# A change to a kernel

A Trainium2 kernel in raw Bass. Each change is traced through the code before it is run; then its result is given, and at the end why.

## The inputs

From the reference program:

~~~python
D_MODEL = 2048
BATCH = 1
SEQ = 256
DEPTH = 1
HEAD_DIM = 64
Q_BLOCK = 128
A_GROUPS = ((128, 1), (512, 4), (2048, 16))
A_HEADS_PER_GROUP = 4
A_HEADS = A_HEADS_PER_GROUP * len(A_GROUPS)
B_HEADS = 8
B_KV_HEADS = 2
B_WINDOW = 128
C_HEADS = 12
C_KV_HEADS = 2
CMP_BLOCK = 32
CMP_STRIDE = 16
CMP_HIDDEN = 256
SLC_BLOCK = 64
SLC_TOPK = 16
C_WINDOW = 512
N_BRANCHES = 3
D_FF = 5632
RMS_EPS = 1e-6
NEG_INF = -1e30
A_OUT = A_HEADS_PER_GROUP * HEAD_DIM
B_OUT = B_HEADS * HEAD_DIM
C_OUT = C_HEADS * HEAD_DIM
A_QKV_COLS = 3 * A_HEADS * HEAD_DIM
B_Q_COLS = B_HEADS * HEAD_DIM
B_KV_COLS = 2 * B_KV_HEADS * HEAD_DIM
C_Q_COLS = C_HEADS * HEAD_DIM
C_KV_COLS = 6 * C_KV_HEADS * HEAD_DIM
C_GATE_COLS = 3 * C_HEADS
GATE_COLS = N_BRANCHES * D_MODEL
IN_COLS = A_QKV_COLS + B_Q_COLS + B_KV_COLS + C_Q_COLS + C_KV_COLS + C_GATE_COLS + GATE_COLS
DEPTH_2 = 2
GRID_W = 64
D_MIX = D_MODEL
N_MIXERS = 4
D_GROUP = D_MIX // N_MIXERS
N_NA_HEADS = D_GROUP // HEAD_DIM
def setup_inputs(seed=0):
    out = dict(first_inputs(seed))
    for name, value in second_inputs(seed + 1).items():
        if name != "x":
            out[name + "_2"] = value
    return out
def setup_inputs(seed=0):
    import zlib
    import numpy as np
    out = dict(_drawn_inputs(seed))
    spreads = {}
    factors = {'qk_gain': 3.149,
     'sinks': 8.0,
     'cmp_pos': 8.0,
     'ffn2_norm': 2.83,
     'norm_g_2': 8.0,
     'b_ada_2': 7.006,
     'na_rel_bias_2': 8.0,
     'conv_b_2': 8.0,
     'conv_ln_g_2': 8.0,
     'conv_ln_b_2': 8.0,
     'final_g_2': 5.523}
    for name, (base, spread) in spreads.items():
        noise = np.random.default_rng([zlib.crc32(name.encode()), seed]).standard_normal(out[name].shape)
        drawn = base * np.exp(spread * noise) if base else spread * noise
        out[name] = __import__('jax').numpy.asarray(drawn.astype(out[name].dtype))
    for name, factor in factors.items():
        out[name] = (out[name] * factor).astype(out[name].dtype)
    return out
~~~

## The kernel

This version passes the check below. Parts that the changes do not touch are left out, as marked.

~~~python
from contextlib import ExitStack
from math import prod
import numpy as np
import concourse.bass as bass
from concourse import mybir
F32 = mybir.dt.float32
F32R = mybir.dt.float32r
ALU = mybir.AluOpType
ACT = mybir.ActivationFunctionType
AXX = mybir.AxisListType.X
P = 128
S = 256
TT = S // P
D = 2048
DC = D // P
FF = 5632
FC = FF // P
DH = 64
EPS = 1e-6
W2 = 2 * P
KC = 4
SLAB = KC * W2
RING = 4
SPLIT_FFN, SPLIT_MIX = 4, 3
WN, WK = 512, 2
DOWN = FC // WK
NCMP, CMP_STRIDE, CMP_END = 15, 16, 31
TAPS = 31
SHIFT = 16
SQUARE = 32
GU_GROUPS, DOWN_GROUPS = FF // WN, D // WN
GU_SLABS = 16 * GU_GROUPS
FFN_SLABS, FFN_GROUPS = GU_SLABS + DOWN * DOWN_GROUPS, GU_GROUPS + DOWN_GROUPS
PROJ, GATES, BRANCH, OUTG = 18, 24, 24, D // WN
BR_SLABS = 4 + 8 + 16
MIX_SLABS = 4 * PROJ + 4 + 8 + 4 * GATES + BR_SLABS + 8 * OUTG
MIX_GROUPS = PROJ + 1 + GATES + BRANCH + OUTG
PIECE = 26
LAY_SLABS, LAY_GROUPS = 4 * PIECE + 4 + 8 * OUTG, PIECE + 4 + OUTG
S_F1, S_MIX = 0, FFN_SLABS
S_F2 = S_MIX + MIX_SLABS
S_LAY = [S_F2 + FFN_SLABS, S_F2 + FFN_SLABS + LAY_SLABS]
S_END = S_LAY[1] + LAY_SLABS
G_F1, G_MIX = 0, FFN_GROUPS
G_F2 = G_MIX + MIX_GROUPS
G_LAY = [G_F2 + FFN_GROUPS, G_F2 + FFN_GROUPS + LAY_GROUPS]
G_END = G_LAY[1] + LAY_GROUPS
X_READY = [G_F1, G_MIX, G_F2, G_LAY[0], G_LAY[1], G_END]
def bank_pairs():
    pairs = []
    for first, groups, ups in ((G_F1, FFN_GROUPS, GU_GROUPS), (G_MIX, MIX_GROUPS, 0), (G_F2, FFN_GROUPS, GU_GROUPS),
                               (G_LAY[0], LAY_GROUPS, 0), (G_LAY[1], LAY_GROUPS, 0)):
        start = 1 - pairs[-1] if pairs else 0
        pairs += [1 - start] * ups + [(start + i) % 2 for i in range(groups - ups)]
# ... lines 55 to 67 stand in the diff
def proj_at(p):
    return S_MIX + 4 * p + 2 * min(max(p - CMP_P0, 0), CMP_STEPS)
S_CG = proj_at(PROJ)
S_GATES = S_CG + 4
NORMED = {1: (0, 2, 0), 2: (2, 2, 0), 3: (4, 2, 0), 4: (6, 2, 1), 5: (8, 2, 1), 6: (10, 2, 1),
          10: (12, 2, 2), 11: (14, 2, 2), 12: (16, 1, 3), 13: (17, 2, 4), 14: (19, 2, 4), 15: (21, 2, 4),
          16: (23, 1, 5), 17: (24, 1, 5)}
VALUES = {7: (0, 2), 8: (2, 2), 9: (4, 2), 12: (6, 1), 16: (7, 1), 17: (8, 1)}
CMP_GROUP = 0
LAST_OF = ((0, 6, 9), (4, 12, 12), (12, 17, 17))
HEADS_AT = {6: 0, 10: 1, 14: 2, 18: 3, 22: 4}
A_COLS, B_Q, C_Q, C_KV = 2304, 2304, 3072, 3840
CGATE0, GATE0 = 4608, 4644
NEG = 1e33
def slopes(n):
    return [float(v) for v in np.float32(2.0) ** (np.float32(-8.0) * np.arange(1, n + 1, dtype=np.float32) / np.float32(n))]
SL_A, SL_B, SL_C = slopes(12), slopes(8), slopes(12)
HALF = S // 2 + 1
CONST, _at = {}, 0
for _name, _w in (("ident", P), ("ones", P), ("blocks", P), ("eps", 1),
                  ("dist", 5 * S), ("cdist", 2 * NCMP), ("cmask", 2 * NCMP),
                  ("cos", S), ("sin", S), ("dpos", 2 * S), ("dneg", 2 * S),
                  ("dft", 2 * P), ("dcos", 2 * HALF), ("dsin", 2 * HALF), ("wmask", DH)):
    CONST[_name] = (_at, _at + _w)
    _at += _w
CONST_COLS = _at
PIECES = (10, 11, 2, 3, 4, 6, 7, 8, 0, 1, 5, 9, 12)
OUT_ORDER = ((0, 0, 4), (1, 0, 4), (0, 4, 8), (1, 4, 8), (2, 0, 8), (3, 0, 8))
OUT_DONE = (12, 16, 24, 32)
GATE_AT = (5, 9, 21, 29)
BASE_END, MIX_END = CONST["eps"][1], CONST["cmask"][1]
def constant_table():
    c = np.zeros((P, CONST_COLS), np.float32)
    def put(name, value):
        a, b = CONST[name]
        c[:value.shape[0], a:b] = value
    p = np.arange(P)
    put("ident", np.eye(P))
    put("ones", np.ones((P, P)))
    put("blocks", (p[:, None] // DH == p[None, :] // DH).astype(float))
    put("eps", np.full((P, 1), EPS))
    t = np.arange(S)
    d = t[:, None] - t[None, :]
    def tiles(keep, dist=d):
        m = np.where(keep, dist, NEG)
        return m[P:, :]
    put("dist", np.concatenate([tiles((d >= 0) & (d <= 128)), tiles((d >= 0) & (d % 4 == 0)),
                                tiles((d >= 0) & (d % 16 == 0)), tiles((d >= 0) & (d <= 127)),
                                tiles(d >= 0)], axis=1))
    dc = t[:, None] - (CMP_STRIDE * np.arange(NCMP) + CMP_END)[None, :]
    put("cdist", np.concatenate([np.where(dc >= 0, dc, NEG)[:P], np.where(dc >= 0, dc, NEG)[P:]], 1))
    put("cmask", np.concatenate([(dc >= 0)[:P], (dc >= 0)[P:]], 1).astype(float))
    half = DH // 2
    inv = np.float32(10000.0) ** (-np.arange(half, dtype=np.float32) / np.float32(half))
    ang = (t.astype(np.float32)[:, None] * inv[None, :]).astype(np.float64)
    put("cos", np.cos(ang).T[p % half])
    put("sin", np.sin(ang).T[p % half] * np.where(p % DH < half, -1.0, 1.0)[:, None])
    dts = (t[None, :] - t[:, None]).astype(float)
    put("dpos", np.concatenate([np.maximum(dts, 0)[:P], np.maximum(dts, 0)[P:]], 1))
    put("dneg", np.concatenate([np.maximum(-dts, 0)[:P], np.maximum(-dts, 0)[P:]], 1))
    a = 2 * np.pi * np.outer(p, p) / P
    put("dft", np.concatenate([np.cos(a), np.sin(a)], 1))
    a = 2 * np.pi * (np.outer(t, t) % S) / S
    n = 1 / np.sqrt(S * P)
    put("dcos", np.concatenate([n * np.cos(a)[:P, :HALF], n * np.cos(a)[P:, :HALF]], 1))
    put("dsin", np.concatenate([-n * np.sin(a)[:P, :HALF], -n * np.sin(a)[P:, :HALF]], 1))
    col = p % DH
    start = np.clip(col - 8, 0, DH - 16)
    kc = np.arange(DH)
    put("wmask", np.where((kc[None] >= start[:, None]) & (kc[None] < start[:, None] + 16), 0.0, -1e30))
    return c
PARAM_TILES = [
    [("ffn1_norm", 16)],
    [("mix_norm", 16), ("ffn2_norm", 16), ("cmp_pos", 32), ("qk_gain", 6), ("norm_g_2", 32)],
    [("b_ada_2", 96), ("c_2", 16)],
    [("conv_w_2a", 124)], [("conv_w_2b", 124)],
    [("conv_b_2", 8), ("conv_ln_g_2", 8), ("conv_ln_b_2", 8)],
]
PCOL, _at = {}, 0
for _tile in PARAM_TILES:
# ... lines 148 to 153 left out
SILU = AT + 2 * FC * S
ADA_RING = SILU + 2 * WN
ADA_ACC = ADA_RING + 2 * SLAB
# ... lines 157 to 185 left out
UN = max(DIST + MIX_END - BASE_END, ADA_ACC + 2 * WN)
# ... lines 187 to 191 left out
assert YRS + S <= LATE_AT and FINAL_B + D <= CT and DIAG + 2 * WN <= UPAD
# ... lines 193 to 206 left out
def build(nc, a, out, const, marks, final):
    ctx = ExitStack()
    with ctx:
# ... lines 210 to 225 left out
        ssq = sb("ssq", [P, 2, TT, 4])
# ... lines 227 to 253 left out
        ada_split = over("ada_split", [P, 2, WN], F32R, u_at + ADA_ACC)
# ... lines 255 to 257 left out
        ps = ctx.enter_context(nc.psum_tensor("ps", [P, 8, 512], F32))
        def u(start, *shape):
            v = U[0:shape[0], start:start + prod(shape[1:])]
            if len(shape) == 3:
                v = v.rearrange("p (a b) -> p a b", a=shape[1])
            if len(shape) == 4:
                v = v.rearrange("p (a b c) -> p a b c", a=shape[1], b=shape[2])
            return v
# ... lines 266 to 301 left out
        ada_step, ada_load, ada_red = sem("ada_step"), sem("ada_load"), sem("ada_red")
        ada_split_done, ada_picked = sem("ada_split_done"), sem("ada_picked")
# ... lines 304 to 336 left out
        def wide_slabs(w, col, k0=0, k1=DC // WK):
            for k in range(k0, k1):
                n = len(slabs)
                wide.append(n)
                slabs.append([(stage_view(n, WK, WN), rows(w, k * WK, WK)[:, :, col:col + WN])])
        def ffn_slabs(w_gu, w_down):
            for j in range(GU_GROUPS):
                wide_slabs(w_gu, j * WN)
                wide_slabs(w_gu, FF + j * WN)
            for g in range(DOWN_GROUPS):
                wide_slabs(w_down, g * WN, 0, DOWN)
        def stream():
# ... lines 349 to 374 left out
            for p in range(OUTG):
                wide_slabs(a["w_out"][0], p * WN)
            ffn_slabs(a["ffn2_w_gu"][0], a["ffn2_w_down"][0])
            for l in range(2):
# ... lines 379 to 386 left out
                for p, q0, q1 in OUT_ORDER:
                    wide_slabs(a["w_out_2"][l], p * WN, q0, q1)
# ... lines 389 to 403 left out
        nth, nth_pool, nth_vec, slot, before, _user, _k = {}, {}, {}, {}, {}, {}, 0
# ... lines 405 to 433 left out
        def slab_part(n, which, width=SLAB):
# ... lines 435 to 549 left out
        def _(sp):
# ... lines 551 to 555 left out
            def load_ada(f, m):
# ... lines 557 to 561 left out
                sp.dma_start(u(ADA_RING, P, 2, WK, WN)[:, m % 2], w[:, k * WK:(k + 1) * WK, b * WN:(b + 1) * WN]
# ... lines 563 to 576 left out
            for b in range(4):
                cols = slice(b * WN, (b + 1) * WN)
# ... lines 579 to 622 left out
        def _(pool):
# ... lines 624 to 627 left out
            for n in range(S_END):
                if n == S_MIX + 8:
                    pool.wait_ge(slab_done, S_MIX)
                    pool.wait_ge(ada_red, ADA_GROUPS)
# ... lines 632 to 634 left out
                if n == S_LAY[0] + 3:
                    pool.wait_ge(slab_done, S_LAY[0])
                    pool.wait_ge(ada_red, 2 * ADA_GROUPS)
# ... lines 638 to 656 left out
        def _(pe):
# ... lines 658 to 722 left out
            def wide_passes(pair, n, stationary, first, last):
                w = [slab_part(n, i).rearrange("p (c w) -> p c w", c=WK) for i in range(2)]
                pe.wait_ge(hi_done, nth[n])
                for kk in range(WK):
# ... lines 727 to 731 left out
                for kk in range(WK):
                    for T in range(TT):
                        ins = mm(ps[:, 2 * pair + T, :], stationary(kk, 0)[:, T * P:(T + 1) * P], w[1][:, kk, :],
                                 start=False, stop=last and kk == WK - 1)
                ins.then_inc(slab_done, 1)
            def last_passes(pair, n, stationary, r):
                w = [slab_part(n, i).rearrange("p (c w) -> p c w", c=WK) for i in range(2)]
                pe.wait_ge(hi_done, nth[n])
                for T in range(TT):
                    for kk in range(WK):
# ... lines 742 to 745 left out
                    for kk in range(WK):
                        ins = mm(ps[:, 2 * pair + T, :], stationary(kk, 0)[:, T * P:(T + 1) * P], w[1][:, kk, :],
                                 start=False, stop=kk == WK - 1)
# ... lines 749 to 760 left out
            def turn(r, b, src, T):
                for c in range(4):
                    at = b * WN + c * P
# ... lines 764 to 772 left out
            def ada_reduce(f, b):
                if f + b == 0:
                    pe.wait_ge(*act_out.after("ones"))
                pe.wait_ge(ada_split_done, ADA_GROUPS * f + b + 1)
                if ADA_GROUPS * f + b > 0:
                    pe.wait_ge(ada_picked, ADA_GROUPS * f + b)
                for i in range(2):
                    last = mm(ps[:, 4, :], ones_r[:, :], ada_split[:, i, :], start=i == 0, stop=i == 1)
                last.then_inc(ada_red, 1)
            def ffn(f, s0, g0, r):
                def between(i):
                    for b in range(ADA_GROUPS):
                        if ADA_AT[8 * b + 7] + ADA_SUM == i:
                            ada_reduce(f, b)
                for j in range(GU_GROUPS):
                    for side in range(2):
# ... lines 789 to 792 left out
                        for q in range(8):
# ... lines 794 to 796 left out
                            wide_passes(PAIR[g0] if side else gate_acc(f), n, lambda kk, i, q=q: hx[:, i, WK * q + kk, :], q == 0, q == 7)
# ... lines 798 to 804 left out
                s1, g1 = s0 + GU_SLABS, g0 + GU_GROUPS
                for d in range(DOWN_GROUPS):
# ... lines 807 to 811 left out
                    for q in range(DOWN):
                        n = s1 + DOWN * d + q
                        if d == 0 and q == DOWN - 2:
                            pe.wait_ge(act_lo, GU_GROUPS * (f + 1))
                        act_ = lambda kk, i, q=q: ats[:, i, (WK * q + kk) * S:(WK * q + kk + 1) * S]
                        if (d, q) == (DOWN_GROUPS - 1, DOWN - 1):
                            last_passes(PAIR[g1 + d], n, act_, r + 1)
                        else:
                            wide_passes(PAIR[g1 + d], n, act_, q == 0, q == DOWN - 1)
# ... lines 821 to 1028 left out
            for p in range(OUTG):
                pe.wait_ge(evacuated, g + p - 1)
                for q in range(8):
                    if p == 0:
                        pe.wait_ge(*merged_ready.after(q))
                    merged_ = lambda kk, i, q=q: msp[:, i, WK * q + kk, :]
# ... lines 1035 to 1040 left out
            for l in range(2):
# ... lines 1042 to 1095 left out
                        last.then_inc(*pe_out.mark("fp", l, c))
                    if p == 21:
                        pe.wait_ge(*vec_out.after("ysum", l))
                        mm(ps[:, 1, 0:S], ones, yrs, start=True, stop=True).then_inc(*pe_out.mark("mean", l))
                    if p == 23:
                        pe.wait_ge(*vec_out.after("qsum", l))
                        mm(ps[:, 1, 0:S], ones, yrs, start=True, stop=True).then_inc(*pe_out.mark("var", l))
                g, n = g0 + PIECE, s0 + 4 * PIECE
                def head_norms():
                    for c in range(2):
                        pe.wait_ge(*act_out.after("rsq", l, c))
                        mm(ps[:, 6 + c, :], blocks, u(LSQ + 512 * c, P, 512), start=True, stop=True).then_inc(*pe_out.mark("rstat", l, c))
                def square_product(k, moving):
                    pe.wait_ge(*slab_loaded(n + k))
                    pe.wait_ge(evacuated, g + k - 1)
                    for c in range(2):
                        for j in range(4):
                            last = mm(acc(g + k)[:, c * S:(c + 1) * S], stage_view(n + k, KC, W2)[:, j, c * P:(c + 1) * P],
                                      moving[:, j, :], start=j == 0, stop=j == 3)
                    last.then_inc(slab_done, 1)
                pe.wait_ge(*vec_out.after("fy", l, 3))
                square_product(0, fx)
                head_norms()
                square_product(1, fx)
                pe.wait_ge(*act_out.after("csilu", l))
                square_product(2, cy)
                square_product(3, cy)
                g, n = g + 4, n + 4
                for p, q0, q1 in OUT_ORDER:
                    if q0 == 0:
                        pe.wait_ge(evacuated, g + p - 1)
                    for q in range(q0, q1):
                        if p == 0 and q in (0, 4, 6):
                            pe.wait_ge(*h_ready.after("cat", l, {0: 0, 4: 1, 6: 2}[q]))
                        cat = lambda kk, i, q=q: hx[:, i, WK * q + kk, :]
                        if (p, q) == (OUTG - 1, 7):
                            last_passes(PAIR[g + p], n, cat, 4 + l)
                        else:
                            wide_passes(PAIR[g + p], n, cat, q == 0, q == 7)
                        n += 1
                        if q == 3:
                            pe.wait_ge(*vec_out.after("diag", l, p))
                            if p > 1:
                                pe.wait_ge(*act_out.after("gate_b", l, p - 2))
                            mm(ps[:, 6 + p % 2, :], ones, u(DIAGS[p % 2], P, WN), start=True, stop=True
                               ).then_inc(*pe_out.mark("gate_b", l, p))
        @block.scalar
        def _(act):
            fn = nc.scalar.activation
            def chained(ins, *key):
                ins.then_inc(*act_out.mark(*key))
                act.wait_ge(*act_out.after(*key))
            act.dma_start(base[:, 0:P], const[:, 0:P]).then_inc(ident_in, 16)
            for b in range(4):
                cols = slice(b * WN, (b + 1) * WN)
                act.dma_start(x[:, 1, cols], a["x"][0, P:2 * P, cols]).then_inc(x_in[b], 16)
                if b == 0:
                    act.dma_start(rowbuf[0:16, 0, :], by_rows(a["ffn1_norm"][0])).then_inc(gain_in, 16)
            act.dma_start(base[:, P:BASE_END], const[:, P:BASE_END]).then_inc(const_in, 16)
            nc.scalar.preload_act_table_set("silu_and_others")
            cursor = [0]
            def rounded_part(n):
                return fn(slab_part(n, 0, size(n)), stage[:, n % RING, 0:size(n)], ACT.Copy)
            def round_upto(n):
                while cursor[0] <= min(n, len(slabs) - 1):
                    m = cursor[0]
                    if m not in plain:
                        act.wait_ge(*slab_loaded(m))
                        if before[m] is not None:
                            act.wait_ge(slab_done, before[m] + 1)
                        rounded_part(m).then_inc(hi_done, 1)
                    cursor[0] += 1
            square_n = [0]
            def squares(r, b):
                if b == 3:
                    nc.scalar.preload_act_table_set("sqrt_and_others")
                for T in range(TT):
                    if r > 0 and b == 3 and T == 0:
                        act.wait_ge(*x_half.after(r))
                    elif r > 0:
                        act.wait_ge(evacuated, X_READY[r] - 3 + b)
                    if square_n[0]:
                        act.wait_ge(*squared.after(square_n[0] - 1))
                    fn(ps[:, 5, :], x[:, T, b * WN:(b + 1) * WN], ACT.Square, accum_out=ssq[:, r % 2, T, b:b + 1]
                       ).then_inc(*squared.mark(square_n[0]))
                    square_n[0] += 1
            def rstd_of(r):
                act.wait_ge(*mean_done.after(r))
                fn(root[:, r % 2, :], meansq[:, r % 2, :], ACT.Sqrt, bias=eps, scale=1.0 / D).then_inc(*root_done.mark(r))
            def round_h(r, b, gain):
                act.wait_ge(*(block_turned if by_blocks(r, b) else turned).after(r, b))
                for c in range(4):
                    m = 4 * b + c
                    last = fn(hx[:, 0, m, :], turned_x(r, b, c), ACT.Identity, scale=gain[:, m:m + 1])
                    if c % 2:
                        last.then_inc(*rounded.mark(r, b, c // 2))
            def gain_h(r, b, gain, shift):
                act.wait_ge(*turned.after(r, b))
                if b > 1:
                    act.wait_ge(*h_ready.after(r, b - 2))
                for c in range(4):
                    m = 4 * b + c
                    last = fn(shifted(b)[:, c, :], turn_bank(r, b, c // 2)[:, c % 2, :], ACT.Identity, scale=gain[:, m:m + 1],
                              bias=shift[:, m:m + 1])
                    if c % 2:
                        last.then_inc(*gained.mark(r, b, c // 2))
            def silu(f, j, s0, r):
                act.wait_ge(slab_done, s0 + 16 * j + 8)
                act.wait_ge(*rstd_ready.after(r))
                if f + j > 0:
                    act.wait_ge(act_turned, GU_GROUPS * f + j)
                for T in range(TT):
                    last = fn(u(SILU, P, TT, WN)[:, T, :], ps[:, 2 * gate_acc(f) + T, :], ACT.Silu, scale=rstd[:, r, T:T + 1])
                last.then_inc(silu_done, 1)
            def round_act(f, j):
                act.wait_ge(act_turned, GU_GROUPS * f + j + 1)
                for k in range(2):
                    fn(ats[:, 0, (4 * j + 2 * k) * S:(4 * j + 2 * k + 2) * S], ps[:, 6 + k, :], ACT.Copy).then_inc(act_hi, 1)
            def late_params():
                act.wait_ge(small_in, SMALL)
                fn(lgt[:, 0, :], logit[:, :, :].rearrange("p a b -> p (a b)"), ACT.Abs).then_inc(*act_out.mark("labs"))
                act.wait_ge(*act_out.after("labs"))
                fn(lgt[:, 1, :], lgt[:, 0, :], ACT.Exp, scale=-1.0).then_inc(*act_out.mark("lexp"))
                act.wait_ge(*vec_out.after("par", 2))
                fn(cact[:, :], pcol("c_2", 0, DC), ACT.Silu).then_inc(*act_out.mark("cact"))
            def ffn_act(f, s0, g0, r):
                for j in range(GU_GROUPS):
                    for q in range(16):
                        round_upto(s0 + 16 * j + q)
                        if j > 0 and q == 10:
                            round_act(f, j - 1)
                        if (f, j) == (0, 0) and q in (4, 5):
                            act.wait_ge(*h_ready.after(0, 3))
                            squares(0, 2 * (q - 4))
                            squares(0, 2 * (q - 4) + 1)
                        if (f, j, q) == (1, 0, 5):
                            squares(2, 3)
                        if (f, j, q) == (1, 0, 7):
                            rstd_of(2)
                        if (f, j, q) == (0, 0, 8):
                            act.wait_ge(const_in, 16)
                            fn(ones_r[:, :], ones, ACT.Copy).then_inc(*act_out.mark("ones"))
                            rstd_of(0)
                        if q == 11:
                            silu(f, j, s0, r)
                        if (f, j, q) == (0, 0, 15):
                            late_params()
                for i in range(DOWN * DOWN_GROUPS):
                    round_upto(s0 + GU_SLABS + i)
                    if i == 10:
                        round_act(f, GU_GROUPS - 1)
                    if i >= DOWN and i % DOWN == 6:
                        squares(r + 1, i // DOWN - 1)
                    if f == 0 and i >= DOWN and i % DOWN == 10:
                        round_h(1, i // DOWN - 1, pcol("mix_norm", 0, DC))
            act.wait_ge(*vec_out.after("par", 0))
            for b in range(4):
                if b > 1:
                    round_upto(S_F1 + b)
                round_h(0, b, pcol("ffn1_norm", 0, DC))
                round_upto(S_F1 + b)
            ffn_act(0, S_F1, G_F1, 0)
            round_upto(S_MIX + 2)
            squares(1, 3)
            rstd_of(1)
            round_h(1, 3, pcol("mix_norm", 0, DC))
            for p in range(PROJ + 1):
                round_upto(proj_at(p + 1) + 2)
                if p < PROJ and p in NORMED:
# ... lines 1265 to 1269 left out
                    fn(u(SQ + (p % 2) * 512, P, n, S), qk[:, c0:c0 + n, :], ACT.Square).then_inc(*act_out.mark("psq", p))
# ... lines 1271 to 1301 left out
                if p == CMP_P0 + CMP_STEPS + 2:
                    act.wait_ge(*pe_out.after("kcvc"))
                    fn(vc[0:NCMP, :, :], ps[0:NCMP, 6, 128:256].rearrange("p (g d) -> p g d", g=2), ACT.Copy).then_inc(*act_out.mark("vc"))
                    fn(kcs[:, 0, :], ps[:, 6, 64:64 + NCMP], ACT.Square).then_inc(*act_out.mark("kcsq"))
            gg, sA = G_MIX + PROJ, S_GATES
            def exps(un):
                act.wait_ge(*biased.after(un["key"]))
                T = un["T"]
                for i, (col, n) in enumerate(un["softmax"]):
                    last = fn(un["E"][:, col:col + n], un["E"][:, col:col + n], ACT.Exp, bias=negmax[:, T, i:i + 1],
                              accum_out=den[:, T, i:i + 1])
# ... lines 1313 to 1364 left out
            for l in range(2):
# ... lines 1366 to 1374 left out
                for p in range(PIECE + 1):
# ... lines 1376 to 1383 left out
                    if 10 <= p < 18:
                        hh, e = p - 10, p % 2
                        act.wait_ge(*biased.after("na", l, hh))
                        for i in range(TT):
                            cols = na_e[:, e, i * S:(i + 1) * S]
                            last = fn(cols, cols, ACT.Exp, bias=negmax[:, e, i:i + 1], accum_out=den[:, e, i:i + 1])
# ... lines 1390 to 1412 left out
                    if p == 22:
                        act.wait_ge(*vec_out.after("centred", l))
                        fn(u(LSQ, P, 1024), u(CY, P, 1024), ACT.Square).then_inc(*act_out.mark("ysq", l))
# ... lines 1416 to 1429 left out
                for c in range(2):
                    fn(u(LSQ + 512 * c, P, 512), u(CT + (4 + 2 * c) * S, P, 512), ACT.Square).then_inc(*act_out.mark("rsq", l, c))
# ... lines 1432 to 1444 left out
                for i in range(8 * OUTG):
                    round_upto(n + min(i + 4, 8 * OUTG - 1))
                    for p in range(OUTG):
                        if i == GATE_AT[p]:
                            act.wait_ge(*pe_out.after("gate_b", l, p))
                            fn(u(GATE_B, P, D)[:, p * WN:(p + 1) * WN], ps[:, 6 + p % 2, :], ACT.Copy).then_inc(*act_out.mark("gate_b", l, p))
# ... lines 1451 to 1463 left out
        @block.vector
        def _(dve):
            v = nc.vector
            def chained(ins, *key):
                ins.then_inc(*vec_out.mark(*key))
                dve.wait_ge(*vec_out.after(*key))
            def mean(r):
                dve.wait_ge(*squared.after(8 * r + 7))
                v.reduce_sum(meansq[:, r % 2, :], ssq[:, r % 2, :, :], AXX).then_inc(*mean_done.mark(r))
            def rstd_of(r):
                first, step, half = newton[:, 0, :], newton[:, 1, :], newton[:, 2, :]
                dve.wait_ge(*mean_done.after(r))
                chained(v.tensor_scalar(half, meansq[:, r % 2, :], -0.5 / D, -0.5 * EPS, ALU.mult, ALU.add), "half", r)
                dve.wait_ge(*root_done.after(r))
                chained(v.reciprocal(first, root[:, r % 2, :]), "inverse", r)
                chained(v.tensor_tensor(step, first, first, ALU.mult), "square", r)
                chained(v.tensor_tensor(step, step, half, ALU.mult), "step", r)
                v.scalar_tensor_tensor(rstd[:, r, :], step, 1.5, first, ALU.add, ALU.mult).then_inc(*rstd_ready.mark(r))
            def rest_h(r, b, gain):
                for half in range(2):
                    dve.wait_ge(*rounded.after(r, b, half))
                    m = 4 * b + 2 * half
                    for c in range(2):
                        last = v.scalar_tensor_tensor(hx[:, 1, m + c, :], turned_x(r, b, 2 * half + c), gain[:, m + c:m + c + 1],
                                                      hx[:, 0, m + c, :].bitcast(F32), ALU.mult, ALU.subtract)
                last.then_inc(*h_ready.mark(r, b))
            def turn_block(r, b, a):
                tokens, cols = slice(a * SQUARE, (a + 1) * SQUARE), slice(b * WN, (b + 1) * WN)
                src = x[tokens, :, cols].rearrange("p t (c w) -> p t c w", c=4)
                dst = h_plain[:, 1, 4 * b:4 * b + 4, :].rearrange("p c (t s) -> p t c s", t=TT)
                if a == 0:
                    dve.wait_ge(evacuated, X_READY[r] - 3 + b)
                for k in range(P // SQUARE):
                    part = slice(k * SQUARE, (k + 1) * SQUARE)
                    last = v.transpose(dst[part, :, :, tokens], src[:, :, :, part])
                if a == P // SQUARE - 1:
                    last.then_inc(*block_turned.mark(r, b))
            def split_h(r, b):
                for half in range(2):
                    m = 4 * b + 2 * half
                    dve.wait_ge(*gained.after(r, b, half))
                    v.tensor_copy(hx[:, 0, m:m + 2, :], shifted(b)[:, 2 * half:2 * half + 2, :]).then_inc(*h_rounded.mark(r, b, half))
                dve.wait_ge(*h_rounded.after(r, b, 1))
                v.tensor_tensor(hx[:, 1, 4 * b:4 * b + 4, :], shifted(b), hx[:, 0, 4 * b:4 * b + 4, :].bitcast(F32), ALU.subtract
                                ).then_inc(*h_ready.mark(r, b))
            def scale_x(r, b):
                for T in range(TT):
                    cols = slice(b * WN, (b + 1) * WN)
                    v.tensor_scalar(y[:, T, cols], x[:, T, cols], rstd[:, r, T:T + 1], None, ALU.mult).then_inc(*scaled.mark(r, b, T))
            def norm_mix():
                mean(1)
                rstd_of(1)
                dve.wait_ge(*rstd_ready.after(1))
                for T in range(TT):
                    last = v.tensor_scalar(u(LN, P, TT, P)[:, T, :], ident, rstd[:, 1, T:T + 1], None, ALU.mult)
                last.then_inc(*vec_out.mark("rdiag"))
                v.tensor_scalar(half_rstd[:, :], rstd[:, 1, :], 0.5, None, ALU.mult).then_inc(*vec_out.mark("half_rstd"))
                rest_h(1, 3, pcol("mix_norm", 0, DC))
                dve.wait_ge(*pe_out.after("rstd_b"))
                chained(v.tensor_copy(rstd_b[:, :], ps[:, 5, 0:S]), "rstd_b")
            def by_token(n):
                return rstd_b[:, :].unsqueeze(1).broadcast_to([P, n, S])
            def norm_layer(l):
                r, s0 = 3 + l, S_LAY[l]
                mean(r)
                rstd_of(r)
                dve.wait_ge(*rstd_ready.after(r))
                for b in range(3):
                    scale_x(r, b)
                split_h(r, 0)
                scale_x(r, 3)
                slab_lo(s0 + 2)
                split_h(r, 1)
                split_h(r, 2)
                slab_lo(s0 + 3)
                split_h(r, 3)
            def slab_lo(n):
                if n in by_vector:
                    dve.wait_ge(hi_done, nth[n])
                    v.tensor_tensor(slab_part(n, 1), stage[:, n % RING, :], slab_part(n, 0).bitcast(F32), ALU.subtract).then_inc(lo_vec, 1)
# ... lines 1544 to 1551 stand in the diff
                else:
                    dve.wait_ge(ada_load, ADA_LOADS * f + m)
                    ins = v.scalar_tensor_tensor(total, w[:, 0, :], cact[:, 2 * k:2 * k + 1], total, ALU.mult, ALU.add)
                ins.then_inc(ada_step, 1)
# ... lines 1556 to 1561 stand in the diff
            def ada_pick(f, b):
                dve.wait_ge(ada_red, ADA_GROUPS * f + b + 1)
                spread = ps[:, 4, :].rearrange("p (c w) -> p c w", c=4)
                eye = ident.unsqueeze(1).broadcast_to([P, 4, P])
                chained(v.tensor_tensor(spread, spread, eye, ALU.mult), "ada_eye", f, b)
                v.reduce_sum(mod[:, f, 4 * b:4 * b + 4], spread, AXX).then_inc(ada_picked, 1)
            def late_params():
                dve.wait_ge(*pt_done.after(len(PARAM_TILES) - 1))
                for t in range(1, len(PARAM_TILES)):
                    chained(params(t), "par", t)
                for q in (0, 2, 4):
                    last = v.tensor_scalar(pcol("qk_gain", q), pcol("qk_gain", q), DH ** -0.5, None, ALU.mult)
                last.then_inc(*vec_out.mark("gains"))
            def ffn_vec(f, s0, g0, r):
                def gated(j):
                    at = GU_GROUPS * f + j
                    dve.wait_ge(slab_done, s0 + 16 * j + 16)
                    dve.wait_ge(silu_done, at + 1)
                    sil = u(SILU, P, TT, WN)
                    for T in range(TT):
                        last = v.scalar_tensor_tensor(sil[:, T, :], acc2(g0)[:, T, :], rstd[:, r, T:T + 1], sil[:, T, :], ALU.mult, ALU.mult)
                    last.then_inc(evacuated, 1)
                def turn_act(j, a):
                    rows = slice(a * SQUARE, (a + 1) * SQUARE)
                    src = u(SILU, P, TT, WN).rearrange("p t (c w) -> p t c w", c=4)
                    dst = ps[:, 6:8, :].rearrange("p k (c t s) -> p t (k c) s", c=2, t=TT)
                    if a == 0:
                        dve.wait_ge(evacuated, g0 + j + 1)
                    for b in range(P // SQUARE):
                        turned_rows = slice(b * SQUARE, (b + 1) * SQUARE)
                        last = v.transpose(dst[turned_rows, :, :, rows], src[rows, :, :, turned_rows])
                    if a == P // SQUARE - 1:
                        last.then_inc(act_turned, 1)
                def rest_act(j):
                    at = GU_GROUPS * f + j
                    for k in range(2):
                        part = slice((4 * j + 2 * k) * S, (4 * j + 2 * k + 2) * S)
                        dve.wait_ge(act_hi, 2 * at + k + 1)
                        last = v.tensor_tensor(ats[:, 1, part], ps[:, 6 + k, :], ats[:, 0, part].bitcast(F32), ALU.subtract)
                    last.then_inc(act_lo, 1)
                def between(i):
                    if f == 0 or i not in (1, 3):
                        slab_lo(s0 + i)
                    for b in range(ADA_GROUPS):
                        if ADA_AT[8 * b + 7] + ADA_PICK == i:
                            ada_pick(f, b)
                    for m in range(ADA_LOADS):
                        if ADA_AT[m] == i:
                            ada(f, m)
                def residual(d):
                    xs, sums = x[:, :, d * WN:(d + 1) * WN], acc2(g0 + GU_GROUPS + d)
                    if d < DOWN_GROUPS - 1:
                        dve.wait_ge(slab_done, s0 + GU_SLABS + DOWN * (d + 1))
                        v.scalar_tensor_tensor(xs, sums, 0.5, xs, ALU.mult, ALU.add).then_inc(evacuated, 1)
                    else:
                        dve.wait_ge(*token_half.after(r + 1))
                        v.scalar_tensor_tensor(xs[:, 0], sums[:, 0], 0.5, xs[:, 0], ALU.mult, ALU.add).then_inc(*x_half.mark(r + 1))
                        dve.wait_ge(slab_done, s0 + GU_SLABS + DOWN * (d + 1))
                        v.scalar_tensor_tensor(xs[:, 1], sums[:, 1], 0.5, xs[:, 1], ALU.mult, ALU.add).then_inc(evacuated, 1)
                for j in range(GU_GROUPS):
                    for q in range(16):
                        if j > 0 and q == 3:
                            gated(j - 1)
                        between(16 * j + q)
                        if j > 0 and 4 <= q < 8:
                            turn_act(j - 1, q - 4)
                        if j > 0 and q == 11:
                            rest_act(j - 1)
                        if (j, q) == (0, 7):
                            mean(r)
                        if (j, q) == (0, 9):
                            rstd_of(r)
                        if (f, j, q) == (0, 0, 13):
                            late_params()
                        if (f, j, q) == (0, 1, 1):
                            dve.wait_ge(*act_out.after("cact"))
                        if f == 0 and 2 <= j < 7 and q == 1:
                            log_sigmoid(j - 2)
                for i in range(DOWN * DOWN_GROUPS):
                    if i == 3:
                        gated(GU_GROUPS - 1)
                    between(GU_SLABS + i)
# ... lines 1644 to 1647 left out
                    if i >= DOWN and i % DOWN == 3:
                        residual(i // DOWN - 1)
                    if f == 0 and i >= DOWN and 4 <= i % DOWN < 8:
                        turn_block(1, i // DOWN - 1, i % DOWN - 4)
                    if f == 0 and i >= DOWN and i % DOWN == 11:
                        rest_h(1, i // DOWN - 1, pcol("mix_norm", 0, DC))
                modulation(f)
                residual(DOWN_GROUPS - 1)
            def modulation(f):
                dve.wait_ge(ada_picked, ADA_GROUPS * (f + 1))
# ... lines 1658 to 1842 left out
            for p in range(OUTG + 1):
# ... lines 1844 to 1846 left out
                if p > 0:
                    X, sums = x[:, :, (p - 1) * WN:p * WN], acc2(g + p - 1)
# ... lines 1849 to 1872 left out
            for l in range(2):
# ... lines 1874 to 2088 left out
                def residual(p):
                    dve.wait_ge(*act_out.after("gate_b", l, p))
                    cols = slice(p * WN, (p + 1) * WN)
# ... lines 2092 to 2094 left out
                    for T in parts:
                        dve.wait_ge(*(token_half.after(4 + l) if halves and T.start == 0 else (slab_done, n + OUT_DONE[p])))
                        sums = acc2(g + p)[:, T, :]
                        chained(v.tensor_tensor(sums, sums, gate.broadcast_to([P, T.stop - T.start, WN]), ALU.mult), "ogate", l, p, T.start)
                        v.tensor_tensor(x[:, T, cols], x[:, T, cols], sums, ALU.add).then_inc(
                            *(x_half.mark(4 + l) if halves and T.start == 0 else (evacuated, 1)))
                    if l == 1:
                        dve.wait_ge(final_in, 16)
                        for T in parts:
# ... lines 2104 to 2106 left out
                            last = v.tensor_tensor(u(RES, P, TT, D)[:, T, cols], x[:, T, cols],
                                                   u(FINAL_B, P, 1, D)[:, :, cols].broadcast_to([P, T.stop - T.start, WN]), ALU.mult)
# ... lines 2109 to 2148 left out
~~~

## The check

Each version is built for the chip and then run in the instruction-level simulator with its race detector on. The run must end, and the outputs must be finite and agree with the reference within bounds. A version can fail by a data race, a semaphore race, a deadlock, NaN or inf, wrong values, a read of memory that it has not written, or a refusal by the build. The simulator fills memory that was never written with NaN and refuses most reads of bytes that still belong to an earlier tile. The race detector takes semaphore waits and drains, with what follows from them, as order. Queue order serves between TensorE's matmuls and transposes, except in the row-tile case below; on another engine it does not order a compute instruction's write after an earlier compute instruction's read, whatever the distance. It also counts as data races, when nothing orders them, two engines on one PSUM bank and 32-partition quadrant, reads included; two matmuls from different row tiles of one tiling mode into one bank and quadrant; and two Pool instructions in which different Q7 cores both read or both write the same 16 partitions, the cores being counted from each operand's start partition. A wait on an engine's compute instruction covers its earlier compute instructions. Most reads of SBUF or PSUM bytes last written under another tensor's name are refused, padding included.

## Change 1, to the kernel above

~~~diff
--- before.py
+++ after.py
@@ -55,13 +55,13 @@
     return pairs
 PAIR = bank_pairs()
 ADA_GROUPS, ADA_LOADS = 12, 96
-ADA_SUM, ADA_PICK = 1, 2
+ADA_SUM, ADA_PICK = 2, 7
 ADA_EARLY = 64
 def ada_places():
     free = [i for i in range(25, GU_SLABS) if i % 16 not in range(3, 9)]
     early = [free[m * len(free) // ADA_EARLY] for m in range(ADA_EARLY)]
     late = ADA_LOADS - ADA_EARLY
-    return early + [GU_SLABS + 9 + m * (DOWN * DOWN_GROUPS - 20) // late for m in range(late)]
+    return early + [GU_SLABS + 9 + m * (DOWN * DOWN_GROUPS - 24) // late for m in range(late)]
 ADA_AT = ada_places()
 PCOLS = (15, *range(15), 16, 17)
 CMP_P0, CMP_STEPS = 3, 4
@@ -1544,8 +1544,6 @@
             def ada(f, m):
                 b, k = m // 8, m % 8
                 dve.wait_ge(ada_in[m % 2], 16 * ((ADA_LOADS * f + m) // 2 + 1))
-                if k == 0 and ADA_GROUPS * f + b >= 1:
-                    dve.wait_ge(ada_red, ADA_GROUPS * f + b)
                 w, total = u(ADA_RING, P, 2, WK, WN)[:, m % 2], u(ADA_ACC + WN, P, WN)
                 if k == 0:
                     ins = v.tensor_scalar(total, w[:, 0, :], cact[:, 0:1], None, ALU.mult)
@@ -1556,6 +1554,8 @@
                 dve.wait_ge(ada_step, ADA_LOADS * f + m + 1)
                 v.scalar_tensor_tensor(total, w[:, 1, :], cact[:, 2 * k + 1:2 * k + 2], total, ALU.mult, ALU.add).then_inc(ada_load, 1)
                 if k == 7:
+                    if ADA_GROUPS * f + b >= 1:
+                        dve.wait_ge(ada_red, ADA_GROUPS * f + b)
                     dve.wait_ge(ada_load, ADA_LOADS * f + m + 1)
                     chained(v.tensor_copy(ada_split[:, 0, :], total), "ada_hi", f, b)
                     v.tensor_tensor(ada_split[:, 1, :], total, ada_split[:, 0, :].bitcast(F32), ALU.subtract).then_inc(ada_split_done, 1)
~~~

### Trace

1. The hunks.
 - Constants: `ADA_SUM` 1→2 and `ADA_PICK` 2→7 move PE's `ada_reduce` and DVE's `ada_pick` (PSUM bank 4, `ada_red`, `ada_picked`).
 - `ada_places`: the late divisor term goes from -20 to -24, which changes `ADA_AT[64:96]`.
 - `ada`, first place: the `k == 0` wait on `ada_red` is removed, ahead of the write of `total` = `u(ADA_ACC + WN, P, WN)`.
 - `ada`, second place: the same wait appears at `k == 7`, ahead of the writes to `ada_split`.

2. Places. `GU_SLABS` = 176 and `DOWN * DOWN_GROUPS` = 88. `free` has 7 entries in 25..31 and 10 in each of nine blocks, 97 in all. Early place m is `free[m*97//64]`; late place m' is 185 + 2m'. The `k == 7` places are 41, 59, 77, 95, 114, 138, 156, 174, 199, 215, 231, 247. Reduces fall two later (43, 61, ..., 176, 201, ..., 249), picks seven later (48, 66, ..., 181, 206, ..., 254). All are below 264, so every group is summed and picked before `modulation(f)` waits for `ADA_GROUPS * (f + 1)`.

3. Does the later pick deadlock with the next reduce? The reduce of group 1 at 61 needs `ada_picked` >= 1, given at 48. The tightest gap is late: reduce at 217 against the previous pick at 206. The pick is always earlier in the plan. At `k == 7` of group 1 (59), DVE waits for `ada_red` >= 1, PE's reduce at 43. No cycle appears in the printed lines.

4. Is bank 4 held longer in a harmful way? The picks of one group and the reduce of the next are tied by `ada_picked`. The last pick moves from 250+2 = 252 to 254, still inside the FFN. The PE turn banks stand in left-out lines, so nothing more is claimed here.

5. What did the removed wait protect? `ada_split = over("ada_split", [P, 2, WN], F32R, u_at + ADA_ACC)` covers columns ADA_ACC to ADA_ACC + 2*WN. `total` is `u(ADA_ACC + WN, P, WN)`, exactly the bytes of `ada_split[:, 1, :]`. The final subtraction of a group is therefore in place, and `UN` reserves only `ADA_ACC + 2 * WN`. The next group's `k == 0` `tensor_scalar(total, ...)` overwrites the second operand of the reduce: `mm(ps[:, 4, :], ones_r[:, :], ada_split[:, i, :], ...)` with i = 1.

6. Does something else order that write after the read? Group 0, f = 0: `k == 7` is at 41. m = 8 has index 8*97//64 = 12, and `free[12]` = 43. DVE in `between(43)` does `slab_lo(s0 + 43)`, no pick (the pick is at 48), then `ada(0, 8)`.
 - Its waits are `ada_in[0]` >= 16*5 and, for k = 0, nothing on `ada_red`.
 - The load into ring slot 0 concerns the ring reads by DVE, not `ada_split`; part of `load_ada` is left out, but its visible target is only `ADA_RING`.
 - `slab_lo` waits on `hi_done`, which through ACT needs `slab_done` of an earlier user of a slab slot; that user must precede slab 43.
 - The reduce stands in PE's `between(43)`. A `slab_done` of slabs before it does not cover it, and the last `gated` (place 35) waited only for slab_done 32. The next is at 51.

7. Were these accesses ordered by the pick too? With the old constants the pick of group 0 was at 43, and `between` puts picks before `ada`, so `ada_pick`'s wait on `ada_red` covered it as well. With the pick at 48 that cover is gone. The relocated wait first runs for group 1 at place 59, after all the overwriting of `total` by m = 8 to 15.

8. Other groups. Group 4: `k == 7` at 114, m = 40 at `free[60]` = 121, pick at 121 earlier in the same `between`, so ordered. Group 7: 174, m = 64 at 185, pick at 181, ordered. Late group 8: `k == 7` at 199, m = 72 at 201, pick at 206, reduce at 201: open again. Group 3 (95, m = 32 at 97, reduce at 97) is open too. The fault repeats.

9. Is the moved wait enough for `ada_split[:, 0, :]`? That half is written only at `k == 7`, after `ada_red` >= b, so it closes. Only the half shared with `total` is left open. The chain into `total` by `ada_step` and `ada_load` is intact on DVE.

10. Weighing. DVE's write of `total` at place 43 and PE's read of `ada_split[:, 1, :]` at place 43 touch the same SBUF bytes with no semaphore between them, from the first group on. Depending on timing the reduce could also read bytes last written under `U`, or sum a wrong low part; both follow from the same missing order. The race detector should report the unordered pair, so a data race is the forecast.

Verdict before the run: it fails with a data race (chance of passing: 4 in 100).

### Result

The version failed with a data race.

~~~text
RaceCondition: Single-core race (core 0)
WRITE(U_52) without proper synchronization with prior op WRITE(ada_split_54) which is DVE instruction #109, but this WRITE is only synchronized with DVE instructions through #108.
Prior Instruction I-29383 : DVE TensorTensor wait:S[vector_results]>=17 out=[dt.float32r@ada_split_54_set+512:[[1024, 128], [1, 512]]] in=[dt.float32@U_52_set+28160:[[28672, 128], [1, 512]], dt.float32@ada_split_54_set:[[1024, 128], [1, 512]]] op=AluOpType.subtract  update:S[ada_split_done]++1
Current Instruction I-29387 : DVE TensorScalarPtr wait:S[ada_in0]>=80 out=[dt.float32@U_52_set+28160:[[28672, 128], [1, 512]]] in=[dt.float32@U_52_set+25600:[[28672, 128], [1, 512]], dt.float32@cact_set:[[16, 128], [1, 1]]] op0=AluOpType.mult reverse0=False op1=AluOpType.bypass reverse1=False apply_transpose=False is_tensor_scalar_addr=False is_scalar_tensor_tensor=False is_tensor_tensor_scan=False negate_second_output=False  update:S[ada_step]++1
Prior Instruction Traceback:
  File
~~~

## Why change 1 failed

Another version passed the same check. Against the failing version:

~~~diff
--- before.py
+++ after.py
@@ -1176,7 +1176,7 @@
                         act.wait_ge(evacuated, X_READY[r] - 3 + b)
                     if square_n[0]:
                         act.wait_ge(*squared.after(square_n[0] - 1))
-                    fn(ps[:, 5, :], x[:, T, b * WN:(b + 1) * WN], ACT.Square, accum_out=ssq[:, r % 2, T, b:b + 1]
+                    fn(ps[:, 7 if r in (1, 3) and b < 3 else 5, :], x[:, T, b * WN:(b + 1) * WN], ACT.Square, accum_out=ssq[:, r % 2, T, b:b + 1]
                        ).then_inc(*squared.mark(square_n[0]))
                     square_n[0] += 1
             def rstd_of(r):
@@ -1544,7 +1544,9 @@
             def ada(f, m):
                 b, k = m // 8, m % 8
                 dve.wait_ge(ada_in[m % 2], 16 * ((ADA_LOADS * f + m) // 2 + 1))
-                w, total = u(ADA_RING, P, 2, WK, WN)[:, m % 2], u(ADA_ACC + WN, P, WN)
+                if k == 0 and ADA_GROUPS * f + b >= 1:
+                    dve.wait_ge(ada_split_done, ADA_GROUPS * f + b)
+                w, total = u(ADA_RING, P, 2, WK, WN)[:, m % 2], ps[:, 5, :]
                 if k == 0:
                     ins = v.tensor_scalar(total, w[:, 0, :], cact[:, 0:1], None, ALU.mult)
                 else:
~~~

`ada_split[:, 1, :]` and `total` = `u(ADA_ACC + WN, P, WN)` are the same bytes. I-29383 is the last subtraction of group 0. It writes that half and signals only `ada_split_done`. I-29387 is `ada(0, 8)` with k = 0: its wait `ada_in0>=80` is 16 * (8 // 2 + 1). It overwrites the half knowing DVE only through #108, while the subtraction is #109.

The removed `k == 0` wait on `ada_red` gave the order through PE, whose reduce waits for `ada_split_done`. The old pick place, 41 + 2 = 43, also waited on `ada_red` just before `ada(0, 8)`; it is now 48. The rule that queue order does not serve here comes from the message and the stated check.

The repair cures this. `total` moves to `ps[:, 5, :]`, so the next group's writes of `total` no longer land in `ada_split`. The new `ada_split_done` wait orders the next write of `total` after the subtraction that reads it. The square scratch goes to bank 7 for r = 1 and 3 with b < 3, since bank 5 now holds the running total.

The same gap leaves PE's read of `ada_split[:, 1, :]` unordered with DVE's overwrite, and the overview page of the Trainium skill calls such unsynced access a real hazard; not run.

The trace in hindsight. The forecast was right. Steps 5 to 7 decided it: the shared bytes, the missing wait at m = 8 and the pick moved from 43 to 48. The place numbers recount correctly. Step 1 is loose on `ada_places`: the -20 to -24 term stands in the dividend, not the divisor `late`, and it changes only `ADA_AT[72:96]`, since the first eight late places stay 185 to 199.

The trace named another pair from the same gap, PE's read against DVE's write. The message reports DVE's subtraction against DVE's next `tensor_scalar`, which no step raised.

Step 9 is false in "The chain into `total` by `ada_step` and `ada_load` is intact on DVE": between groups the last writer of those bytes is the subtraction, which signals `ada_split_done`, and DVE knew only through #108.

Steps 4 and 6 touched left-out lines (turn banks, `load_ada`). The message settles the missing order at m = 8, not the PE pair. The passing version has neither: `total` lies in bank 5, and `ada_split` is rewritten only after `ada_red`.

To carry over. When a wait is moved later on an engine whose buffer aliases another name, list every access that the old wait ordered through other engines, including that engine's own last write to the same bytes, and check whether a moved later step had been giving the same order.
